# Transformer layer with windowed attention, Fourier mixing and gated convolutional feed-forward

A Trainium2 kernel in raw Bass, and a series of changes to it. Each change is traced through the code, then its result is given.

The kernel runs one layer over two sequences of 512 rows, held as eight 128-row tiles in `acc`. The sync engine loads and stores, gpsimd computes `rstd` and scales the residual, the tensor engine multiplies hi and lo operand parts into the eight banks of `ps`, and the vector and scalar engines drain those banks, normalise and split operands. A loop over the sequences does the Fourier mixing and the windowed attention into `mix32`; four column passes then apply `w_o`, and eleven chunks of two tiles make up the feed-forward part. Every engine has its own instruction stream, so order comes from semaphores whose wait counts grow with the loop index. `Chain` counts the vector engine's own completions where one of its results feeds its next instruction.

## The inputs

The reference program's inputs, by name, type and shape:

~~~text
x_prompt: float32 [1, 512, 1024]
x_sample: float32 [1, 512, 1024]
ln_in_g: float32 [1024]
ln_in_b: float32 [1024]
rel_table: float32 [32, 8]
w_in: float32 [1, 1024, 1280]
attn_sink: float32 [1, 8]
w_fourier: float32 [1, 4, 128, 128]
g_attn: float32 [1, 512]
g_fourier: float32 [1, 512]
w_o: float32 [1, 1024, 1024]
ln1_g: float32 [1, 1024]
ln1_b: float32 [1, 1024]
w_up: float32 [1, 1024, 5632]
conv_w: float32 [1, 3, 5632]
conv_b: float32 [1, 5632]
w_down: float32 [1, 2816, 1024]
ln2_g: float32 [1, 1024]
ln2_b: float32 [1, 1024]
~~~

## The kernel

This version passes the check below. Parts that the changes do not touch are left out, as marked.

~~~python
import math
from contextlib import ExitStack, contextmanager
import numpy as np
import concourse.bass as bass
from concourse import mybir
F32 = mybir.dt.float32
F32R = mybir.dt.float32r
ALU = mybir.AluOpType
ACT = mybir.ActivationFunctionType
P = 128
D = 1024
SEQ = 512
NSEQ = 2
KT = D // P
TT = NSEQ * SEQ // P
TB = SEQ // P
HD = 64
HEADS = 8
KV = 2
GRP = HEADS // KV
ATTN_W = HEADS * HD
FG = 4
BUCKETS = 32
WINDOW = 128
D_FF = 2816
FT = D_FF // P
CHUNK = 2
CHUNKS = FT // CHUNK
EPS = 1e-5
ALPHA = 2.0 ** 0.25
QK_SCALE = HD ** -0.5
NEG = -1e30
RELS = 512
WO_Q = 256
PAIRS = 5
K_TILE, V_TILE = 8, 9
ORDER = (0, 2, 1, 3)
V_LNIN_G, V_LNIN_B, V_LN1_G, V_LN1_B, V_GMIX = 0, 8, 16, 24, 32
class Chain:
    def __init__(self, eng, sem):
        self.eng, self.sem, self.base, self.k = eng, sem, 0, 0
    def mark(self, ins):
        ins.then_inc(self.sem, 1)
        self.k += 1
    def settle(self):
        self.eng.wait_ge(self.sem, self.base + self.k)
    @contextmanager
    def loop(self, i, start, count, per):
        first = self.base + self.k
        self.base, self.k = first + (i - start) * per, 0
        yield
        assert self.k == per, self.k
        self.base, self.k = first + count * per, 0
def key_blocks(blk):
    return [kb for kb in (blk - 1, blk, blk + 1) if 0 <= kb < TB]
def pt_before(u):
    return sum(len(key_blocks(v // KV)) for v in range(u))
def build(nc, x_prompt, x_sample, ln_in_g, ln_in_b, rel_table, w_in, attn_sink, w_fourier, g_attn,
# ... lines 59 to 62 left out
    def at(name, shape, dt, off):
        return nc.alloc_sbuf_tensor_at(name, shape, dt, offset=base + off)
    def keep(name, shape, dt=F32):
        t = at(name, shape, dt, top["at"])
        top["at"] += (4 * int(np.prod(shape[1:])) + 31) // 32 * 32
        return t
# ... lines 69 to 94 left out
    R = top["at"]
# ... lines 96 to 156 left out
    rel_dram = nc.dram_tensor("rel_scratch", [HEADS, P, RELS], F32)
    with ExitStack() as ctx:
        ps = ctx.enter_context(nc.psum_tensor("ps", [P, 8, 512], F32))
        def sem(name):
            return ctx.enter_context(nc.semaphore(name))
# ... lines 162 to 165 left out
        up_in = [sem("up_in0"), sem("up_in1")]
        dve_waited, act_waited = sem("dve_waited"), sem("act_waited")
        (dve_chain, halfneg_set, tab_set, var_ready, rstd_ready, norm_ready, rows_ps, vec_ready, xT_ps,
         y_ready, xT_split, win_hi_done, win_lo_done, proj_ps, proj_out, setup_hi, setup_lo,
         setup_ps, ab_hi_done, ab_lo_done, rel_ready, sink_ready, x0_ready, gb_scaled) = [sem(n) for n in (
            "dve_chain", "halfneg_set", "tab_set", "var_ready", "rstd_ready", "norm_ready", "rows_ps",
            "vec_ready", "xT_ps", "y_ready", "xT_split", "win_hi_done", "win_lo_done",
            "proj_ps", "proj_out", "setup_hi", "setup_lo", "setup_ps", "ab_hi_done", "ab_lo_done",
            "rel_ready", "sink_ready", "x0_ready", "gb_scaled")]
        (x32_ready, x_hi, x_lo, ch_ps, uv_hi, uv_lo, pq_ready, uv32_ready, y_ps, ssf_ready, vf_ready,
         rf_ready, y32_ready, yT_ps, yT_out) = [sem(n) for n in (
            "x32_ready", "x_hi", "x_lo", "ch_ps", "uv_hi", "uv_lo", "pq_ready", "uv32_ready", "y_ps",
            "ssf_ready", "vf_ready", "rf_ready", "y32_ready", "yT_ps", "yT_out")]
        (vst_ready, vz_zero, qk_hi, qk_lo, v_ps, vz_hi, vz_lo, s_ps, logit_done, nm_ready, exp_done,
         p_ready, pt_ps, pt_hi, pt_lo, pv_done, o_out, ss_done, va_ready, ra_ready) = [sem(n) for n in (
            "vst_ready", "vz_zero", "qk_hi", "qk_lo", "v_ps", "vz_hi", "vz_lo", "s_ps", "logit_done",
            "nm_ready", "exp_done", "p_ready", "pt_ps", "pt_hi", "pt_lo", "pv_done", "o_out", "ss_done",
            "va_ready", "ra_ready")]
        (mix_hi_done, mix_lo_done, wo_hi, wo_lo, d_ps, d_free) = [sem(n) for n in (
            "mix_hi_done", "mix_lo_done", "wo_hi", "wo_lo", "d_ps", "d_free")]
        (x1T_ps, y1_ready, x1T_split, up_hi, up_lo, dn_hi, dn_lo, up_ps, hc_ready,
         conv_done, gelu_done, g_ready, g_hi, g_lo, dn_ps, dn_free, y_norm, y_gain, y_ready2) = [
            sem(n) for n in (
                "x1T_ps", "y1_ready", "x1T_split", "up_hi", "up_lo", "dn_hi", "dn_lo",
                "up_ps", "hc_ready", "conv_done", "gelu_done", "g_ready", "g_hi", "g_lo",
                "dn_ps", "dn_free", "y_norm", "y_gain", "y_ready2")]
        block = ctx.enter_context(nc.Block())
        x_tiles = [x.rearrange("b (t p) d -> (b t) p d", p=P)[t] for x in (x_prompt, x_sample) for t in range(TB)]
        y_tiles = [y.rearrange("b (t p) d -> (b t) p d", p=P)[t] for y in (y_prompt, y_sample) for t in range(TB)]
        win_v = w_in[0].rearrange("(k p) c -> p k c", p=P)
        up_v = w_up[0].rearrange("(k p) c -> p k c", p=P)
        dn_v = w_down[0].rearrange("(f p) n -> p f n", p=P)
        def f32(ap):
            return ap.bitcast(F32)
        @block.sync
        def _(sp):
            for t in range(TB):
                sp.dma_start(acc[:, t, :], x_tiles[t]).then_inc(x_in[t], 16)
            for n in range(2):
                sp.dma_start(win_raw[:, :, n, :], win_v[:, :, ATTN_W + n * P:ATTN_W + (n + 1) * P]).then_inc(win_in, 32)
            for t in range(TB, TT):
                sp.dma_start(acc[:, t, :], x_tiles[t]).then_inc(x_in[t], 16)
            with sp.Fori(0, 2) as i:
                sp.wait_ge(win_lo_done, 4 + i * 4)
# ... lines 210 to 224 left out
            for n in range(4):
                if n:
                    sp.wait_ge(wo_lo, 8 * n)
                cols = slice(n * WO_Q, (n + 1) * WO_Q)
                for kv in range(KV):
                    rows = w_o[0, kv * 256:(kv + 1) * 256, cols].rearrange("(j d) n -> d j n", d=HD)
                    sp.dma_start(wo_raw[kv * HD:(kv + 1) * HD, 0:4, :], rows).then_inc(wo_in, 16)
                sp.dma_start(wo_raw[:, 4:8, :], w_o[0, ATTN_W:D, cols].rearrange("(g d) n -> d g n", d=P)).then_inc(wo_in, 16)
            def load_up(c, u):
                for part in range(2):
                    col = c * (CHUNK * P) + part * D_FF + u * P
                    cs = slice(col, col + P) if isinstance(col, int) else bass.ds(col, P)
                    sp.dma_start(up_raw[u][:, :, part, :], up_v[:, :, cs]).then_inc(up_in[u], 16)
            def load_dn(c):
                rows = slice(c * CHUNK, (c + 1) * CHUNK) if isinstance(c, int) else bass.ds(c * CHUNK, CHUNK)
                sp.dma_start(dn_raw[:], dn_v[:, rows, :]).then_inc(dn_in, 16)
            load_up(0, 0)
            sp.wait_ge(d_ps, 16 * 4)
            load_up(0, 1)
            load_dn(0)
# ... lines 245 to 261 left out
            for t in range(TT):
                sp.wait_ge(y_ready2, t + 1)
                sp.dma_start(y_tiles[t], acc[:, t, :]).then_inc(y_out, 16)
            sp.wait_ge(y_out, 16 * TT)
        @block.gpsimd
        def _(pool):
# ... lines 268 to 270 left out
            def ln_rstd(t, done):
                pool.wait_ge(var_ready, done + t + 1)
                pool.tensor_tensor(rstd[:, t:t + 1], ve[:, t:t + 1], half_neg[:, 0:1], ALU.pow).then_inc(rstd_ready, 1)
            def scale_vectors(n):
                pool.wait_ge(gb_in, 32 * (n + 1))
                pool.tensor_scalar(gain_bc[:], gain_bc[:], ALPHA, None, ALU.mult).then_inc(gb_scaled, 1)
                pool.tensor_scalar(bias_bc[:], bias_bc[:], ALPHA, None, ALU.mult).then_inc(gb_scaled, 1)
                pool.wait_ge(gb_scaled, 2 * (n + 1) + n * TT)
            def residual(n, t, transposed):
                pool.wait_ge(transposed, KT * (t // TB + 1))
                pool.tensor_tensor(acc[:, t, :], acc[:, t, :], gain_bc[:], ALU.mult).then_inc(gb_scaled, 1)
                pool.wait_ge(gb_scaled, 2 * (n + 1) + n * TT + t + 1)
                pool.tensor_tensor(acc[:, t, :], acc[:, t, :], bias_bc[:], ALU.add).then_inc(x0_ready, 1)
            for t in range(TT):
                ln_rstd(t, 0)
# ... lines 286 to 303 left out
            for t in range(TT):
                ln_rstd(t, 2 * TT)
                pool.wait_ge(y_gain, t + 1)
                pool.wait_ge(gb_in, 96)
                pool.tensor_tensor(acc[:, t, :], acc[:, t, :], bias_bc[:], ALU.add).then_inc(y_ready2, 1)
        @block.tensor
        def _(pe):
            def mm3(out, whi, wlo, xhi, xlo, start, stop):
                pe.matmul(out, whi, xhi, start=start, stop=False)
                pe.matmul(out, whi, xlo, start=False, stop=False)
                return pe.matmul(out, wlo, xhi, start=False, stop=stop)
            def transpose_features(b, norm_base, ps_sem, split_sem):
                pe.wait_ge(norm_ready, norm_base + (b + 1) * TB)
                for k in range(KT):
                    if b * KT + k >= 2:
                        pe.wait_ge(split_sem, b * KT + k - 1)
                    for t in range(TB):
                        last = pe.transpose(ps[:, 6 + k % 2, t * P:(t + 1) * P],
                                            acc[:, b * TB + t, k * P:(k + 1) * P], ident[:])
                    last.then_inc(ps_sem, 1)
            def project(bank, tile, b, lo_count, split_count):
                for k in range(KT):
                    if k % 4 == 0:
                        pe.wait_ge(win_lo_done, lo_count + k // 4 + 1)
                    if split_count is not None:
                        pe.wait_ge(xT_split, split_count + k + 1)
                    last = mm3(ps[:, bank, :], win_hi[:, tile, k, :], win_lo[:, tile, k, :],
                               xT_hi[:, k, b * SEQ:(b + 1) * SEQ], xT_lo[:, k, b * SEQ:(b + 1) * SEQ],
                               k == 0, k == KT - 1)
                return last
# ... lines 334 to 346 left out
            pe.wait_ge(setup_lo, 2)
            pe.wait_ge(vec_ready, 1)
            for r in range(2):
                last = mm3(ps[:, 4 + r, :], ch_hi[:, r, :], ch_lo[:, r, :], wf_hi[:], wf_lo[:], True, True)
# ... lines 351 to 362 left out
            with pe.Fori(0, NSEQ) as b:
# ... lines 364 to 384 left out
                def turn(e):
                    pe.wait_ge(y32_ready, b * 4 + e + 1)
                    if e >= 2:
                        pe.wait_ge(yT_out, b * 4 + e - 1)
                    for g in range(FG):
                        last = pe.transpose(ps[:, 6 + e % 2, g * P:(g + 1) * P], y32[:, e % 2, g, :], ident[:])
                    last.then_inc(yT_ps, 1)
# ... lines 392 to 447 left out
                def square_sums(blk):
                    pe.wait_ge(o_out, b * TB + blk + 1)
                    for j in range(GRP):
                        last = pe.matmul(ps[:, 2, blk:blk + 1], sq[:, j * P:(j + 1) * P], ones[:], start=j == 0, stop=j == GRP - 1)
                    last.then_inc(ss_done, 1)
                scores(0)
                scores(1)
                for u in range(8):
                    turn_probs(u)
                    if u + 2 < 8:
                        scores(u + 2)
                    if u % 2 == 0 and u:
                        square_sums(u // 2 - 1)
                    weigh_values(u)
                square_sums(3)
            with pe.Fori(0, 2) as i:
                for slot in range(2):
                    for t in range(TT):
                        if t == 0:
                            pe.wait_ge(va_ready, NSEQ)
                        pe.wait_ge(d_free, i * 16 + slot * 8 + t + 1)
                        for part in range(2):
                            out = ps[:, (2 * t + part) % 8, 0:WO_Q]
                            for k in range(4 * part, 4 * part + 4):
                                if t in (0, 4):
                                    pe.wait_ge(mix_lo_done, (t // TB) * 8 + k + 1)
                                if t == 0:
                                    pe.wait_ge(wo_lo, i * 16 + slot * 8 + k + 1)
                                whi = mix_hi[:, k, t // TB, (t % TB) * P:(t % TB + 1) * P]
                                wlo = mix_lo[:, k, t // TB, (t % TB) * P:(t % TB + 1) * P]
                                last = mm3(out, whi, wlo, wo_hi_t[slot][:, k, :], wo_lo_t[slot][:, k, :], k % 4 == 0, k % 4 == 3)
                            last.then_inc(d_ps, 1)
            def up(c, u, first):
                for b in range(NSEQ):
                    for part in range(2):
                        bank = 2 * b + part
                        if not first:
                            pe.wait_ge(conv_done, c * 8 + u * 4 - 3 + bank)
                        for k in range(KT):
                            if k % 4 == 0:
# ... lines 488 to 490 left out
                            last = mm3(ps[:, bank, :], up_hi_t[u][:, k, part, :], up_lo_t[u][:, k, part, :],
                                       xT_hi[:, k, b * SEQ:(b + 1) * SEQ], xT_lo[:, k, b * SEQ:(b + 1) * SEQ], k == 0, k == KT - 1)
                        last.then_inc(up_ps, 1)
            def down(c):
                pe.wait_ge(dn_lo, c * 2 + 2)
                pe.wait_ge(g_lo, c * 4 + 4)
                for t in range(TT):
                    for half in range(2):
                        i = 2 * t + half
                        pe.wait_ge(dn_free, c * 16 + i + 1)
                        for f in range(CHUNK):
                            last = mm3(ps[:, 4 + i % 4, :], g_hi_t[:, f, t * P:(t + 1) * P], g_lo_t[:, f, t * P:(t + 1) * P],
                                       dn_hi_t[:, f, half * 512:(half + 1) * 512], dn_lo_t[:, f, half * 512:(half + 1) * 512],
                                       f == 0, f == CHUNK - 1)
                        last.then_inc(dn_ps, 1)
            pe.wait_ge(d_free, 4 + 32)
            transpose_features(0, TT, x1T_ps, x1T_split)
            for b in range(NSEQ):
                if b:
                    transpose_features(1, TT, x1T_ps, x1T_split)
                for part in range(2):
                    for k in range(KT):
                        if k % 4 == 0:
                            pe.wait_ge(up_lo, k // 4 + 1)
                        pe.wait_ge(x1T_split, b * KT + k + 1)
# ... lines 516 to 525 left out
        def _(dve):
            chain = Chain(dve, dve_chain)
            def lo_part(out, full, hi, done):
                dve.tensor_tensor(out, full, f32(hi), ALU.subtract).then_inc(done, 1)
            def ln_stats(t):
                for h in range(2):
                    chain.mark(dve.bn_stats(bn[:, t % 2, h, :], acc[:, t, h * 512:(h + 1) * 512]))
                chain.settle()
                chain.mark(dve.bn_aggr(mv[:, t, :], bn[:, t % 2, :, :]))
                chain.settle()
                dve.tensor_scalar(ve[:, t:t + 1], mv[:, t, 1:2], EPS, None, ALU.add).then_inc(var_ready, 1)
            def ln_norm(t, n):
                dve.wait_ge(rstd_ready, n * TT + t + 1)
                dve.tensor_scalar(acc[:, t, :], acc[:, t, :], mv[:, t, 0:1], rstd[:, t:t + 1],
                                  ALU.subtract, ALU.mult).then_inc(norm_ready, 1)
            def split_features(b, y, y_sem, split_sem):
                for k in range(KT):
                    i = b * KT + k
                    dve.wait_ge(y_sem, i + 1)
                    chain.mark(dve.tensor_copy(xT_hi[:, k, b * SEQ:(b + 1) * SEQ], y[:, k % 2, :]))
                    chain.settle()
                    lo_part(xT_lo[:, k, b * SEQ:(b + 1) * SEQ], y[:, k % 2, :], xT_hi[:, k, b * SEQ:(b + 1) * SEQ], split_sem)
            def split_win(n, tile):
                for h in range(2):
                    ks = slice(4 * h, 4 * h + 4)
                    dve.wait_ge(win_hi_done, n * 4 + 2 * tile + h + 1)
                    lo_part(win_lo[:, tile, ks, :], win_raw[:, ks, tile, :], win_hi[:, tile, ks, :], win_lo_done)
# ... lines 553 to 571 left out
            lo_part(trig_lo[:], trig_raw[:], trig_hi[:], setup_lo)
            dve.tensor_scalar(sink8[:], sink8[:], 1.0 / QK_SCALE, None, ALU.mult).then_inc(sink_ready, 1)
            dve.wait_ge(ab_hi_done, 1)
            lo_part(ab_lo[:].rearrange("p g c d -> p c g d"), ps[:, 4:6, :].rearrange("p c (g d) -> p c g d", g=FG),
                    ab_hi[:].rearrange("p g c d -> p c g d"), ab_lo_done)
            with dve.Fori(1, PAIRS) as n:
                for tile in range(2):
                    split_win(n, tile)
            with dve.Fori(0, NSEQ) as b, chain.loop(b, 0, NSEQ, 1 + 2 * 8):
                dve.wait_ge(proj_out, 4 * PAIRS)
                fT = proj[:, 4:8, bass.ds(b * SEQ, SEQ)].rearrange("p g (h i r) -> p g h i r", h=2, i=2)
                u01, u23 = fT[:, :, 0], fT[:, :, 1]
                chain.mark(dve.tensor_tensor(t32[:], u01, u23, ALU.add))
                dve.tensor_tensor(X32[:, 2:4].rearrange("p s g r -> p g s r"), u01, u23, ALU.subtract).then_inc(x32_ready, 1)
                chain.settle()
                dve.tensor_tensor(X32[:, 0], t32[:, :, 0, :], t32[:, :, 1, :], ALU.add).then_inc(x32_ready, 1)
                dve.tensor_tensor(X32[:, 1], t32[:, :, 0, :], t32[:, :, 1, :], ALU.subtract).then_inc(x32_ready, 1)
                for s in range(4):
                    dve.wait_ge(x_hi, b * 4 + s + 1)
                    lo_part(X_lo[:, s], X32[:, s], X_hi[:, s], x_lo)
                def pair(i):
                    return ps[:, 2 * i:2 * i + 2, :].rearrange("p k (g c d) -> p c (k g) d", g=2, c=2)
                def scale_rows(e):
                    dve.wait_ge(ssf_ready, b * 4 + e + 1)
                    dve.tensor_scalar(vf[:, e:e + 1], ssf[:, e:e + 1], 1.0 / (FG * P), EPS, ALU.mult, ALU.add).then_inc(vf_ready, 1)
                    dve.wait_ge(rf_ready, b * 4 + e + 1)
                    if e >= 2:
                        dve.wait_ge(yT_ps, b * 4 + e - 1)
                    dve.tensor_scalar(y32[:, e % 2].rearrange("p g d -> p (g d)"), ps[:, 4 + e % 2, :], rf[:, e:e + 1], None, ALU.mult).then_inc(y32_ready, 1)
# ... lines 601 to 611 left out
                dve.tensor_tensor(uv32[:, 0], pa, qb, ALU.subtract)
                dve.tensor_tensor(uv32[:, 1], pb, qa, ALU.add).then_inc(uv32_ready, 1)
                dve.tensor_tensor(uv32[:, 2], pa, qb, ALU.add)
                dve.tensor_tensor(uv32[:, 3], qa, pb, ALU.subtract).then_inc(uv32_ready, 1)
# ... lines 616 to 625 left out
                for kv in range(KV):
                    dve.wait_ge(vz_hi, b * 2 + 2)
                    cols = slice(kv * 192, kv * 192 + HD)
                    lo_part(vz_lo_t[:, :, cols], vps[:, :, kv * HD:(kv + 1) * HD], vz_hi_t[:, :, cols], vz_lo)
                def logits(u):
                    blk, kv = divmod(u, KV)
                    kbs = key_blocks(blk)
                    width = len(kbs) * P
                    first = (kbs[0] - blk + 1) * P
                    if u >= 2:
                        dve.wait_ge(pt_ps, b * pt_before(8) + pt_before(u - 1))
                    for j in range(GRP):
                        h = kv * GRP + j
                        dve.wait_ge(s_ps, b * 32 + u * GRP + j + 1)
                        dve.sem_inc(dve_waited, 1)
                        dve.tensor_tensor_reduce(prob[:, u % 2, j, 0:width], ps[:, (u * GRP + j) % 2, 0:width],
                                                 bias8[:, h, first:first + width], 1.0, sink8[:, h:h + 1],
                                                 ALU.add, ALU.max, m8[:, u % 2, j:j + 1]).then_inc(logit_done, 1)
                    dve.wait_ge(logit_done, b * 32 + (u + 1) * GRP)
                    dve.tensor_scalar(negm[:, u % 2, :], m8[:, u % 2, :], -QK_SCALE, None, ALU.mult).then_inc(nm_ready, 1)
                    dve.tensor_tensor(sinkd[:, u % 2, :], sink8[:, kv * GRP:(kv + 1) * GRP], m8[:, u % 2, :], ALU.subtract).then_inc(nm_ready, 1)
                def normalise(u):
                    width = len(key_blocks(u // KV)) * P
                    dve.wait_ge(exp_done, b * 40 + (u + 1) * 5)
                    chain.mark(dve.tensor_tensor(den[:, u % 2, :], rowsum[:, u % 2, :], sinke[:, u % 2, :], ALU.add))
                    chain.settle()
                    chain.mark(dve.reciprocal(rden[:, u % 2, :], den[:, u % 2, :]))
                    chain.settle()
                    for j in range(GRP):
                        dve.tensor_scalar(prob[:, u % 2, j, 0:width], prob[:, u % 2, j, 0:width], rden[:, u % 2, j:j + 1],
                                          None, ALU.mult).then_inc(p_ready, 1)
                dve.wait_ge(bias_in, 16 * HEADS)
                dve.wait_ge(sink_ready, 1)
                logits(0)
                logits(1)
                normalise(0)
                for u in range(8):
# ... lines 663 to 667 left out
                    if u + 2 < 8:
                        logits(u + 2)
                dve.wait_ge(ss_done, b * TB + TB)
                dve.tensor_scalar(va[:], ps[:, 2, 0:TB], 1.0 / ATTN_W, EPS, ALU.mult, ALU.add).then_inc(va_ready, 1)
            def split_wo(n):
                for k in range(8):
                    dve.wait_ge(wo_hi, n * 8 + k + 1)
                    dve.scalar_tensor_tensor(out=wo_lo_t[n % 2][:, k, :], in0=wo_raw[:, k, :], scalar=vec[:, V_GMIX + k:V_GMIX + k + 1],
                                             in1=f32(wo_hi_t[n % 2][:, k, :]), op0=ALU.mult, op1=ALU.subtract).then_inc(wo_lo, 1)
            def split_mix(b):
                for k in range(8):
                    dve.wait_ge(mix_hi_done, b * 8 + k + 1)
                    lo_part(mix_lo[:, k, b, :], mix32[:, k, b, :], mix_hi[:, k, b, :], mix_lo_done)
            split_mix(0)
            split_wo(0)
            split_mix(1)
            dve.wait_ge(ra_ready, NSEQ)
            dve.wait_ge(x0_ready, TT)
            dve.sem_inc(d_free, 4)
            for n in range(4):
                for t in range(TT):
                    if t == 1 and n < 3:
                        split_wo(n + 1)
                    cols = slice(n * WO_Q, (n + 1) * WO_Q)
                    dve.wait_ge(d_ps, n * 16 + 2 * t + 2)
                    chain.mark(dve.scalar_tensor_tensor(out=acc[:, t, cols], in0=ps[:, (2 * t) % 8, 0:WO_Q], scalar=ra[:, t:t + 1],
                                                        in1=acc[:, t, cols], op0=ALU.mult, op1=ALU.add))
                    chain.settle()
                    dve.tensor_tensor(acc[:, t, cols], ps[:, (2 * t + 1) % 8, 0:WO_Q], acc[:, t, cols], ALU.add).then_inc(d_free, 1)
                    if n == 3:
                        dve.wait_ge(d_free, 4 + n * 8 + t + 1)
                        ln_stats(t)
                        if t:
                            ln_norm(t - 1, 1)
            ln_norm(TT - 1, 1)
            def split_up(c, u):
                for h in range(2):
                    ks = slice(4 * h, 4 * h + 4)
                    dve.wait_ge(up_hi, c * 4 + u * 2 + h + 1)
                    lo_part(up_lo_t[u][:, ks], up_raw[u][:, ks], up_hi_t[u][:, ks], up_lo)
            def split_dn(c):
                for f in range(CHUNK):
                    dve.wait_ge(dn_hi, c * 2 + f + 1)
                    lo_part(dn_lo_t[:, f, :], dn_raw[:, f, :], dn_hi_t[:, f, :], dn_lo)
            def conv(c, u, b):
                col = c * CHUNK + u
                n = c * 8 + u * 4 + b * 2
                for part in range(2):
                    w = bass.ds(col + part * FT, 1) if not isinstance(col, int) else slice(col + part * FT, col + part * FT + 1)
                    dve.wait_ge(hc_ready, n + part + 1)
                    chain.mark(dve.scalar_tensor_tensor(out=hc[:, part, b, 1:SEQ], in0=ps[:, 2 * b + part, 0:SEQ - 1], scalar=taps[:, 0, w],
                                                        in1=hc[:, part, b, 1:SEQ], op0=ALU.mult, op1=ALU.add))
                chain.settle()
                for part in range(2):
                    w = bass.ds(col + part * FT, 1) if not isinstance(col, int) else slice(col + part * FT, col + part * FT + 1)
                    dve.scalar_tensor_tensor(out=hc[:, part, b, 0:SEQ - 1], in0=ps[:, 2 * b + part, 1:SEQ], scalar=taps[:, 1, w],
                                             in1=hc[:, part, b, 0:SEQ - 1], op0=ALU.mult, op1=ALU.add).then_inc(conv_done, 1)
            def gate(c, u, b):
                n = c * 4 + u * 2 + b
                dve.wait_ge(gelu_done, n + 1)
                dve.tensor_tensor(hc[:, 0, b, :], hc[:, 0, b, :], hc[:, 1, b, :], ALU.mult).then_inc(g_ready, 1)
                dve.wait_ge(g_hi, n + 1)
                lo_part(g_lo_t[:, u, b * SEQ:(b + 1) * SEQ], hc[:, 0, b, :], g_hi_t[:, u, b * SEQ:(b + 1) * SEQ], g_lo)
            def add_down(c, t, half):
                dve.wait_ge(dn_ps, c * 16 + 2 * t + half + 1)
                cols = slice(half * 512, (half + 1) * 512)
                dve.tensor_tensor(acc[:, t, cols], ps[:, 4 + (2 * t + half) % 4, :], acc[:, t, cols], ALU.add).then_inc(dn_free, 1)
            def chunk(c, with_down, with_next):
                if with_down:
                    split_up(c, 1)
                for b in range(NSEQ):
                    conv(c, 0, b)
                if with_down:
                    for t in range(TT):
                        for half in range(2):
                            add_down(c - 1, t, half)
                if with_next:
                    split_up(c + 1, 0)
                split_dn(c)
                for b in range(NSEQ):
                    gate(c, 0, b)
                for b in range(NSEQ):
                    conv(c, 1, b)
                    gate(c, 1, b)
            split_up(0, 0)
            split_features(0, yE, y1_ready, x1T_split)
            split_up(0, 1)
            split_features(1, yE, y1_ready, x1T_split)
            chunk(0, False, True)
            dve.sem_inc(dn_free, 4)
            dve.wait_ge(x0_ready, 2 * TT)
            with dve.Fori(1, CHUNKS - 1) as c, chain.loop(c, 1, CHUNKS - 2, 8):
                chunk(c, True, True)
            chunk(CHUNKS - 1, True, False)
            c = CHUNKS - 1
            def gain(t):
                dve.wait_ge(y_norm, t + 1)
                dve.wait_ge(gb_in, 96)
                dve.tensor_tensor(acc[:, t, :], acc[:, t, :], gain_bc[:], ALU.mult).then_inc(y_gain, 1)
            for t in range(TT):
                for half in range(2):
                    add_down(c, t, half)
                dve.wait_ge(dn_free, 4 + c * 16 + 2 * t + 2)
                ln_stats(t)
                if t:
                    gain(t - 1)
                dve.wait_ge(rstd_ready, 2 * TT + t + 1)
                dve.scalar_tensor_tensor(out=nmr[:, t:t + 1], in0=mv[:, t, 0:1], scalar=-1.0, in1=rstd[:, t:t + 1],
                                         op0=ALU.mult, op1=ALU.mult).then_inc(norm_ready, 1)
            gain(TT - 1)
        @block.scalar
        def _(act):
            def copy(out, in_, done=None, amount=1):
                ins = act.activation(out, in_, ACT.Copy)
                if done is not None:
                    ins.then_inc(done, amount)
                return ins
# ... lines 785 to 807 left out
            copy(taps[:], ps[:, 4, 64:240].rearrange("p (r c) -> p r c", r=2), vec_ready)
            act.wait_ge(vec_ready, 1)
            def split_win(n, tile):
                for h in range(2):
                    ks = slice(4 * h, 4 * h + 4)
                    copy(win_hi[:, tile, ks, :], win_raw[:, ks, tile, :], win_hi_done)
            def affine_features(b, y, vg, vb, ps_sem, y_sem, split_sem):
                for k in range(KT):
                    i = b * KT + k
                    act.wait_ge(ps_sem, i + 1)
                    if i >= 2:
                        act.wait_ge(split_sem, i - 1)
                    act.activation(y[:, k % 2, :], ps[:, 6 + k % 2, :], ACT.Identity, bias=vec[:, vb + k:vb + k + 1],
                                   scale=vec[:, vg + k:vg + k + 1]).then_inc(y_sem, 1)
            def project_out(place, bank, b, count):
                act.wait_ge(proj_ps, count)
                copy(proj[:, place, b * SEQ:(b + 1) * SEQ], ps[:, bank, :], proj_out)
# ... lines 825 to 850 left out
            with act.Fori(1, PAIRS - 1) as n:
                for tile in range(2):
                    for b in range(NSEQ):
                        act.wait_ge(proj_ps, n * 4 + 2 * tile + b + 1)
                        act.sem_inc(act_waited, 1)
                        copy(proj[:, bass.ds(n * 2 - 2 + tile, 1), b * SEQ:(b + 1) * SEQ].rearrange("p o s -> p (o s)"), ps[:, 2 * tile + b, :], proj_out)
                    if tile == 0:
# ... lines 858 to 860 left out
                for b in range(NSEQ):
                    project_out(6 + tile, 2 * tile + b, b, 4 * (PAIRS - 1) + 2 * tile + b + 1)
            with act.Fori(0, NSEQ) as b:
                for s in range(4):
                    act.wait_ge(x32_ready, b * 3 + (2, 3, 1, 1)[s])
                    copy(X_hi[:, s], X32[:, s], x_hi)
                def pair(i):
                    return ps[:, 2 * i:2 * i + 2, :].rearrange("p k (g c d) -> p c (k g) d", g=2, c=2)
                def squares(e):
                    if e:
                        act.wait_ge(ssf_ready, b * 4 + e)
                    act.wait_ge(y_ps, b * 4 + e + 1)
                    act.activation(sq[:], ps[:, 4 + e % 2, :], ACT.Square, accum_out=ssf[:, e:e + 1]).then_inc(ssf_ready, 1)
                def turned(e):
                    act.wait_ge(yT_ps, b * 4 + e + 1)
                    act.sem_inc(act_waited, 1)
                    dst = mix32[:, 4:8, bass.ds(b, 1), :].rearrange("p g o (q r) -> p g (o q) r", r=4)[:, :, :, ORDER[e]]
                    copy(dst, ps[:, 6 + e % 2, :].rearrange("p (g q) -> p g q", g=FG), yT_out)
                for e in range(2):
                    act.wait_ge(ch_ps, b * 4 + e + 1)
                    for c in range(2):
                        ins = copy(uv_hi_t[:, e, c], pair(e)[:, c])
                    ins.then_inc(uv_hi, 1)
                squares(0)
                squares(1)
# ... lines 886 to 893 left out
                    copy(uv_hi_t[:, e % 2], uv32[:, 2 * (e - 2):2 * (e - 2) + 2], uv_hi)
                    if e == 2:
                        turned(1)
                squares(2)
                squares(3)
                turned(2)
                turned(3)
                act.wait_ge(uv_lo, b * 4 + 4)
                act.wait_ge(ch_ps, b * 4 + 4)
                act.sem_inc(act_waited, 1)
                for i, tile in enumerate((K_TILE, 0, 1, 2, 3)):
                    copy(qk_hi_t[:, 4 if i == 0 else tile, :], proj[:, tile, bass.ds(b * SEQ, SEQ)], qk_hi)
                act.wait_ge(v_ps, b + 1)
                vps = ps[:, 2, :].rearrange("p (t c) -> p t c", t=TB)
                for kv in range(KV):
                    copy(vz_hi_t[:, :, kv * 192:kv * 192 + HD], vps[:, :, kv * HD:(kv + 1) * HD], vz_hi)
                def exps(u):
                    width = len(key_blocks(u // KV)) * P
                    act.wait_ge(nm_ready, b * 16 + 2 * u + 2)
                    for j in range(GRP):
                        act.activation(prob[:, u % 2, j, 0:width], prob[:, u % 2, j, 0:width], ACT.Exp,
                                       bias=negm[:, u % 2, j:j + 1], scale=QK_SCALE,
                                       accum_out=rowsum[:, u % 2, j:j + 1]).then_inc(exp_done, 1)
                    act.activation(sinke[:, u % 2, :], sinkd[:, u % 2, :], ACT.Exp, scale=QK_SCALE).then_inc(exp_done, 1)
                exps(0)
                exps(1)
                for u in range(8):
                    blk = u // KV
                    for i in range(len(key_blocks(blk))):
                        act.wait_ge(pt_ps, b * pt_before(8) + pt_before(u) + i + 1)
                        if i == 0 and u:
                            act.wait_ge(pv_done, b * 8 + u)
                        copy(pT_hi[:, i, :], ps[:, 4 + i, :], pt_hi)
                    if u + 2 < 8:
                        exps(u + 2)
                    if u % 2 == 1:
                        act.wait_ge(pv_done, b * 8 + u + 1)
                        act.sem_inc(act_waited, 1)
                        bank = 7 if blk % 2 == 0 else 3
                        dst = mix32[:, 0:4, bass.ds(b, 1), blk * P:(blk + 1) * P].rearrange("p j o q -> p j (o q)")
                        copy(dst, ps[:, bank, :].rearrange("p (j q) -> p j q", j=GRP))
                        if blk:
                            act.wait_ge(ss_done, b * TB + blk)
                        act.activation(sq[:], ps[:, bank, :], ACT.Square).then_inc(o_out, 1)
            def split_wo(n):
                act.wait_ge(wo_in, 48 * (n + 1))
                if n >= 2:
                    act.wait_ge(d_ps, 16 * (n - 1))
                for k in range(8):
                    act.activation(wo_hi_t[n % 2][:, k, :], wo_raw[:, k, :], ACT.Copy, scale=vec[:, V_GMIX + k:V_GMIX + k + 1]).then_inc(wo_hi, 1)
            def split_mix(b):
                for k in range(8):
                    copy(mix_hi[:, k, b, :], mix32[:, k, b, :], mix_hi_done)
            act.wait_ge(o_out, NSEQ * TB)
            act.wait_ge(yT_out, NSEQ * 4)
# ... lines 949 to 955 left out
            def split_up(c, u, slot_count=None):
                act.wait_ge(up_in[u], c * 32 + 32)
                if slot_count is not None:
                    act.wait_ge(up_ps, slot_count)
                for h in range(2):
                    ks = slice(4 * h, 4 * h + 4)
                    copy(up_hi_t[u][:, ks], up_raw[u][:, ks], up_hi)
            def split_dn(c, first):
                act.wait_ge(dn_in, c * 16 + 16)
                if not first:
                    act.wait_ge(dn_ps, c * 16)
                for f in range(CHUNK):
                    copy(dn_hi_t[:, f, :], dn_raw[:, f, :], dn_hi)
            def centre(c, u, b, first):
                col = c * CHUNK + u
                for part in range(2):
                    n = c * 8 + u * 4 + b * 2 + part
                    w = bass.ds(col + part * FT, 1) if not isinstance(col, int) else slice(col + part * FT, col + part * FT + 1)
                    w1 = bass.ds(col + part * FT + 2 * FT, 1) if not isinstance(col, int) else slice(col + part * FT + 2 * FT, col + part * FT + 2 * FT + 1)
                    act.wait_ge(up_ps, n + 1)
                    if part == 0 and not first:
                        act.wait_ge(g_lo, c * 4 + u * 2 + b - 1)
                    act.sem_inc(act_waited, 1)
                    act.activation(hc[:, part, b, :], ps[:, 2 * b + part, :], ACT.Identity, bias=taps[:, 1, w1],
                                   scale=taps[:, 0, w1]).then_inc(hc_ready, 1)
            def gelu(c, u, b):
                act.wait_ge(conv_done, c * 8 + u * 4 + b * 2 + 2)
                act.activation(hc[:, 0, b, :], hc[:, 0, b, :], ACT.Gelu).then_inc(gelu_done, 1)
            def gated_hi(c, u, b, first):
                n = c * 4 + u * 2 + b
                act.wait_ge(g_ready, n + 1)
                if not first:
                    act.wait_ge(dn_ps, c * 16)
                copy(g_hi_t[:, u, b * SEQ:(b + 1) * SEQ], hc[:, 0, b, :], g_hi)
            def chunk(c, first, with_next):
                if not first:
                    split_up(c, 1, c * 8)
                for b in range(NSEQ):
                    centre(c, 0, b, first)
                for b in range(NSEQ):
                    gelu(c, 0, b)
                if with_next:
                    split_up(c + 1, 0, c * 8 + 4)
                split_dn(c, first)
                for b in range(NSEQ):
                    gated_hi(c, 0, b, first)
                for b in range(NSEQ):
                    centre(c, 1, b, False)
                    gelu(c, 1, b)
                    gated_hi(c, 1, b, first)
            act.wait_ge(d_ps, 64)
            split_up(0, 0)
            affine_features(0, yE, V_LN1_G, V_LN1_B, x1T_ps, y1_ready, x1T_split)
# ... lines 1009 to 1014 left out
            for t in range(TT):
                act.wait_ge(norm_ready, 2 * TT + t + 1)
                act.activation(acc[:, t, :], acc[:, t, :], ACT.Identity, bias=nmr[:, t:t + 1], scale=rstd[:, t:t + 1]).then_inc(y_norm, 1)
def position_dft():
    r = np.arange(P)[:, None, None]
    s = 4 * np.arange(P)[None, None, :] + np.arange(4)[None, :, None]
    angle = 2 * np.pi * ((r * s) % SEQ) / SEQ
    return np.stack([np.cos(angle), -np.sin(angle)], axis=1).astype(np.float32)
def channel_dft():
    c = np.arange(P)
    angle = 2 * np.pi * ((c[:, None] * c[None, :]) % P) / P
    return (np.stack([np.cos(angle), np.sin(angle)], axis=1) / math.sqrt(SEQ * P)).astype(np.float32)
def bucket_onehot():
    rel = np.arange(RELS) - 255
    half = BUCKETS // 2
    exact = half // 2
    n = np.abs(rel)
    nf = np.maximum(n, 1).astype(np.float32)
    large = exact + (np.log(nf / np.float32(exact)) / np.float32(math.log(128 / exact)) * np.float32(half - exact)).astype(np.int32)
    bucket = np.where(rel > 0, half, 0) + np.where(n < exact, n, np.minimum(large, half - 1))
    bucket = np.where(n <= WINDOW, bucket, BUCKETS)
    return (np.arange(BUCKETS + 1)[:, None] == bucket[None, :]).astype(np.float32)
_INS = ["x_prompt", "x_sample", "ln_in_g", "ln_in_b", "rel_table", "w_in", "attn_sink", "w_fourier", "g_attn",
        "g_fourier", "w_o", "ln1_g", "ln1_b", "w_up", "conv_w", "conv_b", "w_down", "ln2_g", "ln2_b"]
def kernel(**inputs):
# ... lines 1040 to 1047 left out
    args = [nc.dram_tensor(name, a.shape, mybir.dt.from_np(a.dtype), kind="ExternalInput").ap() for name, a in arrays.items()]
    outs = [nc.dram_tensor(name, (1, SEQ, D), F32, kind="ExternalOutput").ap() for name in ("out_prompt", "out_sample")]
# ... lines 1050 to 1053 left out
~~~

## The check

Each version is built for the chip and then run in the instruction-level simulator with its race detector on. The run must end, and the outputs must be finite and agree with the reference within bounds. A version can fail by a data race (a PSUM bank conflict among them), a semaphore race, a deadlock, NaN or inf, wrong values, a read of memory that it has not written, or a refusal by the build. The simulator fills memory that was never written with NaN and refuses most reads of bytes that still belong to an earlier tile.

## Change 1, to the kernel above

~~~diff
--- before.py
+++ after.py
@@ -867,13 +867,11 @@
                 def pair(i):
                     return ps[:, 2 * i:2 * i + 2, :].rearrange("p k (g c d) -> p c (k g) d", g=2, c=2)
                 def squares(e):
-                    if e:
-                        act.wait_ge(ssf_ready, b * 4 + e)
+                    act.wait_ge(ssf_ready, b * 4 + e)
                     act.wait_ge(y_ps, b * 4 + e + 1)
                     act.activation(sq[:], ps[:, 4 + e % 2, :], ACT.Square, accum_out=ssf[:, e:e + 1]).then_inc(ssf_ready, 1)
                 def turned(e):
                     act.wait_ge(yT_ps, b * 4 + e + 1)
-                    act.sem_inc(act_waited, 1)
                     dst = mix32[:, 4:8, bass.ds(b, 1), :].rearrange("p g o (q r) -> p g (o q) r", r=4)[:, :, :, ORDER[e]]
                     copy(dst, ps[:, 6 + e % 2, :].rearrange("p (g q) -> p g q", g=FG), yT_out)
                 for e in range(2):
~~~

This change makes the `ssf_ready` wait in `squares` unconditional, so that it also runs for `e` equal to 0, and deletes the `act_waited` increment in `turned`. Two things are to be checked: whether `ssf_ready` reaches `b * 4` through earlier `squares` calls alone before `squares(0)` waits, and whether the copy in `turned` from `ps` into `mix32` stays held behind `yT_ps` without that increment.

Each `squares` call carries `.then_inc(ssf_ready, 1)`, and each pass calls it for `e` 0 to 3, which adds 4. With `b` 0 the new wait asks for 0 and is met at once. With `b` 1 it asks for 4; the four activations that supply it stand earlier on the same queue and wait only on first-pass counts, `ssf_ready` up to 3 and `y_ps` up to 4. None stands behind the new wait, so it is met.

In `turned`, `act.wait_ge(yT_ps, b * 4 + e + 1)` now stands directly before the copy. On the tensor engine `turn` sends four transposes into bank `6 + e % 2`, and the fourth carries `last.then_inc(yT_ps, 1)`; the Trainium skill's page TensorE: Matmul & The Clock Gate states that matmuls complete in program order, so the count covers all four. The deleted line only added 1 after that wait. The copy still raises `yT_out`, which `turn` awaits for `e` 2 and 3 before it reuses a bank.

Verdict: it passes the check.

Result: the version passed the check.

## Change 2, on top of change 1

~~~diff
--- before.py
+++ after.py
@@ -181,14 +181,14 @@
             "vst_ready", "vz_zero", "qk_hi", "qk_lo", "v_ps", "vz_hi", "vz_lo", "s_ps", "logit_done",
             "nm_ready", "exp_done", "p_ready", "pt_ps", "pt_hi", "pt_lo", "pv_done", "o_out", "ss_done",
             "va_ready", "ra_ready")]
-        (mix_hi_done, mix_lo_done, wo_hi, wo_lo, d_ps, d_free) = [sem(n) for n in (
-            "mix_hi_done", "mix_lo_done", "wo_hi", "wo_lo", "d_ps", "d_free")]
+        (mix_hi_done, mix_lo_done, wo_hi, wo_lo, d_ps, d_done) = [sem(n) for n in (
+            "mix_hi_done", "mix_lo_done", "wo_hi", "wo_lo", "d_ps", "d_done")]
         (x1T_ps, y1_ready, x1T_split, up_hi, up_lo, dn_hi, dn_lo, up_ps, hc_ready,
-         conv_done, gelu_done, g_ready, g_hi, g_lo, dn_ps, dn_free, y_norm, y_gain, y_ready2) = [
+         conv_done, gelu_done, g_ready, g_hi, g_lo, dn_ps, dn_added, y_norm, y_gain, y_ready2) = [
             sem(n) for n in (
                 "x1T_ps", "y1_ready", "x1T_split", "up_hi", "up_lo", "dn_hi", "dn_lo",
                 "up_ps", "hc_ready", "conv_done", "gelu_done", "g_ready", "g_hi", "g_lo",
-                "dn_ps", "dn_free", "y_norm", "y_gain", "y_ready2")]
+                "dn_ps", "dn_added", "y_norm", "y_gain", "y_ready2")]
         block = ctx.enter_context(nc.Block())
         x_tiles = [x.rearrange("b (t p) d -> (b t) p d", p=P)[t] for x in (x_prompt, x_sample) for t in range(TB)]
         y_tiles = [y.rearrange("b (t p) d -> (b t) p d", p=P)[t] for y in (y_prompt, y_sample) for t in range(TB)]
@@ -463,9 +463,11 @@
             with pe.Fori(0, 2) as i:
                 for slot in range(2):
                     for t in range(TT):
-                        if t == 0:
+                        if t >= 4:
+                            pe.wait_ge(d_done, i * 16 + slot * 8 + t - 3)
+                        elif t == 0:
+                            pe.wait_ge(d_done, i * 16 + slot * 8)
                             pe.wait_ge(va_ready, NSEQ)
-                        pe.wait_ge(d_free, i * 16 + slot * 8 + t + 1)
                         for part in range(2):
                             out = ps[:, (2 * t + part) % 8, 0:WO_Q]
                             for k in range(4 * part, 4 * part + 4):
@@ -497,13 +499,16 @@
                 for t in range(TT):
                     for half in range(2):
                         i = 2 * t + half
-                        pe.wait_ge(dn_free, c * 16 + i + 1)
+                        if i >= 4:
+                            pe.wait_ge(dn_added, c * 16 + i - 3)
+                        elif i == 0:
+                            pe.wait_ge(dn_added, c * 16)
                         for f in range(CHUNK):
                             last = mm3(ps[:, 4 + i % 4, :], g_hi_t[:, f, t * P:(t + 1) * P], g_lo_t[:, f, t * P:(t + 1) * P],
                                        dn_hi_t[:, f, half * 512:(half + 1) * 512], dn_lo_t[:, f, half * 512:(half + 1) * 512],
                                        f == 0, f == CHUNK - 1)
                         last.then_inc(dn_ps, 1)
-            pe.wait_ge(d_free, 4 + 32)
+            pe.wait_ge(d_done, 32)
             transpose_features(0, TT, x1T_ps, x1T_split)
             for b in range(NSEQ):
                 if b:
@@ -579,6 +584,7 @@
                     split_win(n, tile)
             with dve.Fori(0, NSEQ) as b, chain.loop(b, 0, NSEQ, 1 + 2 * 8):
                 dve.wait_ge(proj_out, 4 * PAIRS)
+                dve.wait_ge(ss_done, b * TB)
                 fT = proj[:, 4:8, bass.ds(b * SEQ, SEQ)].rearrange("p g (h i r) -> p g h i r", h=2, i=2)
                 u01, u23 = fT[:, :, 0], fT[:, :, 1]
                 chain.mark(dve.tensor_tensor(t32[:], u01, u23, ALU.add))
@@ -683,7 +689,6 @@
             split_mix(1)
             dve.wait_ge(ra_ready, NSEQ)
             dve.wait_ge(x0_ready, TT)
-            dve.sem_inc(d_free, 4)
             for n in range(4):
                 for t in range(TT):
                     if t == 1 and n < 3:
@@ -693,9 +698,9 @@
                     chain.mark(dve.scalar_tensor_tensor(out=acc[:, t, cols], in0=ps[:, (2 * t) % 8, 0:WO_Q], scalar=ra[:, t:t + 1],
                                                         in1=acc[:, t, cols], op0=ALU.mult, op1=ALU.add))
                     chain.settle()
-                    dve.tensor_tensor(acc[:, t, cols], ps[:, (2 * t + 1) % 8, 0:WO_Q], acc[:, t, cols], ALU.add).then_inc(d_free, 1)
+                    dve.tensor_tensor(acc[:, t, cols], ps[:, (2 * t + 1) % 8, 0:WO_Q], acc[:, t, cols], ALU.add).then_inc(d_done, 1)
                     if n == 3:
-                        dve.wait_ge(d_free, 4 + n * 8 + t + 1)
+                        dve.wait_ge(d_done, n * 8 + t + 1)
                         ln_stats(t)
                         if t:
                             ln_norm(t - 1, 1)
@@ -731,7 +736,7 @@
             def add_down(c, t, half):
                 dve.wait_ge(dn_ps, c * 16 + 2 * t + half + 1)
                 cols = slice(half * 512, (half + 1) * 512)
-                dve.tensor_tensor(acc[:, t, cols], ps[:, 4 + (2 * t + half) % 4, :], acc[:, t, cols], ALU.add).then_inc(dn_free, 1)
+                dve.tensor_tensor(acc[:, t, cols], ps[:, 4 + (2 * t + half) % 4, :], acc[:, t, cols], ALU.add).then_inc(dn_added, 1)
             def chunk(c, with_down, with_next):
                 if with_down:
                     split_up(c, 1)
@@ -754,7 +759,6 @@
             split_up(0, 1)
             split_features(1, yE, y1_ready, x1T_split)
             chunk(0, False, True)
-            dve.sem_inc(dn_free, 4)
             dve.wait_ge(x0_ready, 2 * TT)
             with dve.Fori(1, CHUNKS - 1) as c, chain.loop(c, 1, CHUNKS - 2, 8):
                 chunk(c, True, True)
@@ -767,7 +771,7 @@
             for t in range(TT):
                 for half in range(2):
                     add_down(c, t, half)
-                dve.wait_ge(dn_free, 4 + c * 16 + 2 * t + 2)
+                dve.wait_ge(dn_added, c * 16 + 2 * t + 2)
                 ln_stats(t)
                 if t:
                     gain(t - 1)
@@ -872,6 +876,7 @@
                     act.activation(sq[:], ps[:, 4 + e % 2, :], ACT.Square, accum_out=ssf[:, e:e + 1]).then_inc(ssf_ready, 1)
                 def turned(e):
                     act.wait_ge(yT_ps, b * 4 + e + 1)
+                    act.sem_inc(act_waited, 1)
                     dst = mix32[:, 4:8, bass.ds(b, 1), :].rearrange("p g o (q r) -> p g (o q) r", r=4)[:, :, :, ORDER[e]]
                     copy(dst, ps[:, 6 + e % 2, :].rearrange("p (g q) -> p g q", g=FG), yT_out)
                 for e in range(2):
~~~

This change replaces `d_free` and `dn_free` by `d_done` and `dn_added`, which start without a credit of 4, rewrites their waits, adds a vector-engine `ss_done` wait and restores the increment in `turned`. Two things are to be checked: whether the rewritten waits protect every `ps` bank until its reader finishes, and whether the first matmuls of both phases stay ordered after earlier `ps` users without the credits.

Projection step `t` fills banks `(2 * t + part) % 8`. The add that raises `d_done` follows both reads of its step. From step 4 the wait is 8 per earlier pass plus `t - 3`, which takes in step `t - 4`, the banks' last reader; step 0 awaits all earlier passes, and steps 1 to 3 queue behind it. In `down`, group `i` fills bank `4 + i % 4` and, from `i` 4 on, awaits `c * 16 + i - 3`, the add of group `i - 4`; group 0 awaits `c * 16`, adds issued before the `g_lo` that `down` awaits, and groups 1 to 3 queue behind it. Each reader finishes first.

The first projection matmul stands behind `pe.wait_ge(va_ready, NSEQ)`. That `va` write follows all `logits` reads and `ss_done` 8, hence `o_out` 8 from the last scalar `Square`; both queues are strict FIFO (Trainium skill, PSUM — Partial Sum Buffer). The first `down` matmul stands behind `g_lo` 4, the last increment of `chunk(0, False, True)`. The `ss_done` wait asks for 0, then the 4 already awaited.

Verdict: it passes the check.

Result: the version passed the check.

## Change 3, to the kernel above

~~~diff
--- before.py
+++ after.py
@@ -579,6 +579,7 @@
                     split_win(n, tile)
             with dve.Fori(0, NSEQ) as b, chain.loop(b, 0, NSEQ, 1 + 2 * 8):
                 dve.wait_ge(proj_out, 4 * PAIRS)
+                dve.wait_ge(ss_done, b * TB)
                 fT = proj[:, 4:8, bass.ds(b * SEQ, SEQ)].rearrange("p g (h i r) -> p g h i r", h=2, i=2)
                 u01, u23 = fT[:, :, 0], fT[:, :, 1]
                 chain.mark(dve.tensor_tensor(t32[:], u01, u23, ALU.add))
@@ -637,7 +638,7 @@
                     for j in range(GRP):
                         h = kv * GRP + j
                         dve.wait_ge(s_ps, b * 32 + u * GRP + j + 1)
-                        dve.sem_inc(dve_waited, 1)
+                        dve.wait_ge(sink_ready, 1)
                         dve.tensor_tensor_reduce(prob[:, u % 2, j, 0:width], ps[:, (u * GRP + j) % 2, 0:width],
                                                  bias8[:, h, first:first + width], 1.0, sink8[:, h:h + 1],
                                                  ALU.add, ALU.max, m8[:, u % 2, j:j + 1]).then_inc(logit_done, 1)
~~~

This change adds a wait for `ss_done` at `b * TB` to the top of the vector engine's sequence loop, and in `logits` replaces the `dve_waited` increment by a wait on `sink_ready`. Two things are to be checked: whether `tensor_tensor_reduce` in `logits` is still held until `s_ps` reaches its count, and whether `ss_done` reaches `b * TB` without depending on work behind the new wait.

For each head `logits` issues `dve.wait_ge(s_ps, b * 32 + u * GRP + j + 1)`, then `dve.wait_ge(sink_ready, 1)`, then `tensor_tensor_reduce` on bank `(u * GRP + j) % 2`. Eight units of four heads make 32 counts a pass, so each head awaits its own count. `sink_ready` gets 1 from the `tensor_scalar` that scales `sink8`, and every pass already waits for that 1 before `logits(0)`. The new wait is met on arrival, and the reduce still stands behind the `s_ps` wait ahead of it on the queue. The line it replaces was an increment and held nothing back.

`square_sums` adds 1 to `ss_done` for each of four blocks. With `b` 0 the new wait asks for 0. With `b` 1 it asks for 4, the count that `dve.wait_ge(ss_done, b * TB + TB)` demanded before the first `va` write on the same queue. The four calls that supply it await `o_out` 1 to 4 of the first pass, so none depends on work behind the new wait.

Verdict: it passes the check.

Result: the version passed the check.

## Change 4, on top of change 2

~~~diff
--- before.py
+++ after.py
@@ -584,7 +584,6 @@
                     split_win(n, tile)
             with dve.Fori(0, NSEQ) as b, chain.loop(b, 0, NSEQ, 1 + 2 * 8):
                 dve.wait_ge(proj_out, 4 * PAIRS)
-                dve.wait_ge(ss_done, b * TB)
                 fT = proj[:, 4:8, bass.ds(b * SEQ, SEQ)].rearrange("p g (h i r) -> p g h i r", h=2, i=2)
                 u01, u23 = fT[:, :, 0], fT[:, :, 1]
                 chain.mark(dve.tensor_tensor(t32[:], u01, u23, ALU.add))
~~~

This change deletes the vector engine's wait for `ss_done` at `b * TB` from the top of its loop over the sequences. Two things are to be checked: whether the wait for `ss_done` before `va` is written already gives the second pass the same ordering, and whether the writes of `t32` and `X32` in that pass follow every earlier access to their bytes through the remaining waits.

Before `va` is written the vector queue runs `dve.wait_ge(ss_done, b * TB + TB)`, which asks for 4 in the first pass. The deleted wait asked for 0 in the first pass and 4 in the second. Between the two stand only the `va` write, the loop's back edge and the `proj_out` wait. A count already awaited on the same queue adds no order, so the second pass keeps all that the deleted line gave.

In the first pass `t32` is read by the two instructions that write `X32[:, 0]` and `X32[:, 1]`, and `X32` by the scalar copies and the `lo_part` calls. The copies await `x32_ready` up to 3, and the vector queue awaits `x_hi` up to 4. The `lo_part` calls precede `logits`, whose `logit_done` wait reaches 32 on a strict FIFO queue. Tensor work of the pass precedes `square_sums(3)` in program order, and that call awaits `o_out` 4, the last scalar `Square`; `ss_done` 4 covers both engines. The second-pass writes follow all of them.

Verdict: it passes the check.

Result: the version passed the check.

## Change 5, to the kernel above

~~~diff
--- before.py
+++ after.py
@@ -754,7 +754,6 @@
             split_up(0, 1)
             split_features(1, yE, y1_ready, x1T_split)
             chunk(0, False, True)
-            dve.sem_inc(dn_free, 4)
             dve.wait_ge(x0_ready, 2 * TT)
             with dve.Fori(1, CHUNKS - 1) as c, chain.loop(c, 1, CHUNKS - 2, 8):
                 chunk(c, True, True)
~~~

This change deletes the vector engine's increment of `dn_free` by 4 after `chunk(0, False, True)` and leaves every wait on `dn_free` as it was. Two things are to be checked: whether `dn_free` can reach `c * 16 + i + 1` for each matmul group in `down` from `add_down` alone, and whether it can reach `4 + c * 16 + 2 * t + 2` before each final `ln_stats`.

In `down`, group `i` runs behind `pe.wait_ge(dn_free, c * 16 + i + 1)`, which for chunk 0, group 0 asks for 1. The counts now come from `add_down`, one per call, and `add_down` begins with `dve.wait_ge(dn_ps, c * 16 + 2 * t + half + 1)`, for chunk 0 also 1. `dn_ps` is raised by `last.then_inc(dn_ps, 1)`, behind the `dn_free` wait.

The tensor engine therefore holds with `dn_free` at 0 against 1, and the vector engine, in `chunk(1, True, True)`, holds at its first `add_down` with `dn_ps` at 0 against 1. Each needs the other's first increment. The scalar engine stops in `split_dn` for chunk 1, which awaits `dn_ps` 16, and gpsimd awaits `var_ready` 17 from the final `ln_stats`.

The last wait, `4 + c * 16 + 2 * t + 2` with `c` 10 and `t` 0, asks for 166 where the adds give 162, so it could not be met either. The circle in chunk 0 comes first, and the run cannot end.

Verdict: it deadlocks.

Result: the version deadlocked.

~~~text
DeadlockException: Deadlock detected!
simulate(): machine quiescent with 21 timeline(s) still parked — deadlock:
  core 0 I-2410: parked on DeviceAcquire { device: Engine { engine: PE, component: WAIT_STAGE }, role: OTHER, parts: DeviceParts { mask: 65535, mode: 0 } }
  core 0 I-2410: parked on SemWait { wait: SyncWait { sync_type: semaphore, id: 202, ant_name: Some("dn_free"), wait_mode: sem_ge_reg, wait_value: None, wait_reg: Some("PE_tmp_2407") }, receive_overhead_ns: 29 }
  core 0 I-2411: parked on DeviceAcquire { device: Engine { engine: PE, component: WAIT_STAGE }, role: OTHER, parts: DeviceParts { mask: 65535, mode: 0 } }
  core 0 I-2412: parked on DeviceAcquire { device: Engine { engine: PE, component: WAIT_STAGE }, role: OTHER, parts: DeviceParts { mask: 65535, mode: 0 } }
[cut]
~~~
